# A change to a kernel

A Trainium2 kernel in raw Bass. Each change is traced through the code before it is run; then its result is given, and at the end why.

## The inputs

From the reference program:

~~~python
D_MODEL = 1024
BATCH = 1
SEQ = 512
DEPTH = 2
N_MIXERS = 2
N_GLA = (DEPTH + 1) // 2
N_POOL = DEPTH // 2
EPS = 1e-6
D_FF = 2816
GLA_HEADS = 4
GLA_KD = D_MODEL // 2
GLA_VD = D_MODEL
GLA_DK = GLA_KD // GLA_HEADS
GLA_DV = GLA_VD // GLA_HEADS
GATE_RANK = 16
GATE_TAU = 16.0
CHUNK = 64
POOL_WINDOWS = (2, 4, 8, 16)
POOL_GROUPS = len(POOL_WINDOWS)
POOL_GC = D_MODEL // POOL_GROUPS
MEM_LEN = 256
X_HEADS = 4
X_DH = D_MODEL // X_HEADS
kernel_name = "hybrid_gla_pool_macaron_memxattn"
_drawn_inputs = setup_inputs
def setup_inputs(seed: int = 0) -> dict:
    key = jax.random.key(seed)
    ks = iter(jax.random.split(key, 40))
    def nrm(shape, fan_in):
        return jax.random.normal(next(ks), shape, jnp.float32) * (fan_in ** -0.5)
    def gain(shape):
        return 1.0 + 0.02 * jax.random.normal(next(ks), shape, jnp.float32)
    def small(shape):
        return 0.01 * jax.random.normal(next(ks), shape, jnp.float32)
    D = D_MODEL
    return {
        "x": jax.random.normal(next(ks), (BATCH, SEQ, D), jnp.float32),
        "mem": jax.random.normal(next(ks), (BATCH, MEM_LEN, D), jnp.float32),
        "n_ffn1": gain((DEPTH, D)),
        "ffn1_w_gu": nrm((DEPTH, D, 2 * D_FF), D),
        "ffn1_w_down": nrm((DEPTH, D_FF, D), D_FF),
        "n_mix": gain((DEPTH, D)),
        "gla_w_in": nrm((N_GLA, D, 2 * GLA_KD + 2 * GLA_VD), D),
        "gla_w_g1": nrm((N_GLA, D, GATE_RANK), D),
        "gla_w_g2": nrm((N_GLA, GATE_RANK, GLA_KD), GATE_RANK),
        "gla_b_g": small((N_GLA, GLA_KD)),
        "gla_onorm": gain((N_GLA, GLA_DV)),
        "gla_w_out": nrm((N_GLA, GLA_VD, D), GLA_VD),
        "pool_w": nrm((N_POOL, POOL_GROUPS, POOL_GC, POOL_GC), POOL_GC),
        "pool_b": small((N_POOL, POOL_GROUPS, POOL_GC)),
        "pool_scale": gain((N_POOL, D)),
        "n_xattn": gain((DEPTH, D)),
        "n_mem": gain((DEPTH, D)),
        "x_w_q": nrm((DEPTH, D, D), D),
        "x_w_kv": nrm((DEPTH, D, 2 * D), D),
        "x_w_o": nrm((DEPTH, D, D), D),
        "n_ffn2": gain((DEPTH, D)),
        "ffn2_w_gu": nrm((DEPTH, D, 2 * D_FF), D),
        "ffn2_w_down": nrm((DEPTH, D_FF, D), D_FF),
        "n_final": gain((D,)),
    }
def setup_inputs(seed=0):
    import zlib
    import numpy as np
    out = dict(_drawn_inputs(seed))
    spreads = {}
    factors = {'n_ffn1': 4.032,
     'gla_b_g': 8.0,
     'gla_onorm': 5.109,
     'pool_b': 8.0,
     'pool_scale': 19.359,
     'n_xattn': 8.0,
     'n_mem': 8.0,
     'n_ffn2': 6.351,
     'n_final': 8.442}
    for name, (base, spread) in spreads.items():
        noise = np.random.default_rng([zlib.crc32(name.encode()), seed]).standard_normal(out[name].shape)
        drawn = base * np.exp(spread * noise) if base else spread * noise
        out[name] = __import__('jax').numpy.asarray(drawn.astype(out[name].dtype))
    for name, factor in factors.items():
        out[name] = (out[name] * factor).astype(out[name].dtype)
    return out
~~~

## The kernel

This version passes the check below. Parts that the changes do not touch are left out, as marked.

~~~python
from collections import namedtuple
from contextlib import ExitStack
import concourse.bass as bass
from concourse import mybir
F32 = mybir.dt.float32
F32R = mybir.dt.float32r
I32 = mybir.dt.int32
ALU = mybir.AluOpType
ACT = mybir.ActivationFunctionType
AX_X = mybir.AxisListType.X
P = 128
KB = 1024
def trunk(nc, io, out):
    _, SEQ, D = io.x.shape
    MEM = io.mem.shape[1]
    D_FF = io.ffn1_w_down.shape[1]
    T = SEQ // P
    C = D // P
# ... lines 19 to 23 left out
    TAU = 16.0
# ... lines 25 to 32 left out
    COLS = 256
    assert (SEQ, D, DK, DV, MT, FC) == (512, 1024, P, 2 * P, 2, 22)
    at, slot_end, slot_rows = {}, [], []
    Place = namedtuple("Place", "slot part out")
    placed = {"parts": 0, "outs": 0}
    def place(name, parts, outs, rows=0):
        at[name] = Place(len(slot_end), placed["parts"], placed["outs"])
        placed["parts"] += parts
        placed["outs"] += outs
        if rows:
            slot_end.append(placed["parts"])
            slot_rows.append(rows)
# ... lines 45 to 75 left out
    def place_rest():
        place_ffn(1)
        place_ffn(2)
        place_cross_keys(1)
        for h in range(4):
            place(("xv", 1, h), 2, 2, C)
        place("pool", 8, 8, C)
# ... lines 83 to 89 stand in the diff
    SLOTS = len(slot_end)
    OUTS = placed["outs"]
    LAST = 8
    H_BASE = {0: 0, 1: 8, 2: 16, 3: 24, 4: 32, 6: 40, 7: 48}
    ctx = ExitStack()
    with ctx:
        def sb(name, shape, dt=F32):
            return ctx.enter_context(nc.sbuf_tensor(name, shape, dt))
        def sem(name):
            return ctx.enter_context(nc.semaphore(name))
        x = sb("x", [P, C, SEQ])
        h_hi, h_lo = sb("h_hi", [P, C, SEQ], F32R), sb("h_lo", [P, C, SEQ], F32R)
        raw = sb("raw", [P, 2, C, COLS])
        w_hi, w_lo = sb("w_hi", [P, 2, C, COLS], F32R), sb("w_lo", [P, 2, C, COLS], F32R)
        rms = sb("rms", [P, SEQ])
        rms_tok = sb("rms_tok", [P, T])
        acc = sb("acc", [P, SEQ])
        t = sb("t", [P, 2, SEQ])
        sq = sb("sq", [P, 2, SEQ])
        ident, mask = sb("ident", [P, P]), sb("mask", [P, P])
        mean_d, mean_dv = sb("mean_d", [P, P]), sb("mean_dv", [P, 1])
        eps, idle = sb("eps", [P, 1]), sb("idle", [P, 1])
# ... lines 112 to 124 left out
        NR = sum(r.shape[0] for r in rows)
        cols = sb("cols", [P, NR])
        def col(name, c):
            return cols[:, at_row[name] + c:at_row[name] + c + 1]
        def gain(f, c):
# ... lines 130 to 135 stand in the diff
                    e.enter_context(nc.sbuf_tensor(f"below_{name}", [P, offset // 4], F32))
                return e.enter_context(nc.sbuf_tensor(name, shape, dt))
        x_tok = region("x_tok", 0, [P, T, D])
        vec_rows = region("vec_rows", 88 * KB, [P, P])
        first_rows = region("first_rows", 89 * KB, [P, P])
# ... lines 141 to 147 left out
        S = region("S", 52 * KB, [P, 2, DV])
# ... lines 149 to 181 left out
        y_tok = region("y_tok", 0, [P, T, D])
        ps = ctx.enter_context(nc.psum_tensor("ps", [P, 8, 512], F32))
        names = """first_loaded first_cols_done vec_loaded gates_loaded identity_ready consts_ready mask_ready
# ... lines 185 to 192 left out
                mem_loaded mem_squared mem_root mem_rms_ready mem_scaled mem_transposed m_hi_ready
                m_lo_ready xk_hi_ready xv_hi_ready xq_hi_ready scores_done max_ready neg_max_ready exp_done
                sum_inverted p_ready p_transposed pT_hi_ready pT_lo_ready xo_hi_ready
# ... lines 196 to 220 stand in the diff
            return nc.tensor.matmul(out_ap, left[1], right[0], start=False, stop=last)
        @block.sync
        def _(sp):
            def load_x(g):
                sp.dma_start(x_tok[:, :, g * COLS:(g + 1) * COLS],
                             io.x[0].rearrange("(t p) d -> p t d", p=P)[:, :, g * COLS:(g + 1) * COLS])\
                  .then_inc(x_loaded[g], 16)
            def load(w, split_before, nrows, src):
                if split_before is not None:
                    sp.wait_ge(sig.w_lo_ready, split_before)
                sp.dma_start(raw[:, w % 2, 0:nrows, :], src).then_inc(raw_loaded[w % 2], 16)
            def columns(weight, first_row, nrows, first_col):
                view = weight.rearrange("(k p) n -> p k n", p=P)
                return view[:, first_row:first_row + nrows, bass.ds(first_col, COLS)]
            def load_fixed(name, weight, first_row, nrows, first_col):
                w = at[name].slot
                load(w, w - 1 if w >= 2 else None, nrows, columns(weight, first_row, nrows, first_col))
            def load_ffn(n):
                layer = n // 2
                gu, down = ((io.ffn1_w_gu, io.ffn1_w_down), (io.ffn2_w_gu, io.ffn2_w_down))[n % 2]
# ... lines 241 to 249 stand in the diff
                    load(w0, w0 - 1 + 2 * j, C, columns(gu[layer], 0, C, j * COLS))
                    load(w0 + 1, w0 + 2 * j, C, columns(gu[layer], 0, C, j * COLS + D_FF))
                w0 = at[("down", n, 0, 0)].slot
                with sp.Fori(0, 2) as i:
# ... lines 254 to 264 left out
            def load_cross(i):
                for pair in range(4):
                    load_fixed(("xq", i, pair), io.x_w_q[i], 0, C, pair * COLS)
                if i == 0:
# ... lines 269 to 276 stand in the diff
                    load_fixed(name, io.gla_w_out[0], 0, 4, name[2] * COLS)
                elif name[0] != "c":
                    first = {"Q": 0, "K": D // 2, "V": D, "R": 2 * D}[name[0]]
                    load_fixed(name, io.gla_w_in[0], 0, C, first + int(name[1]) * COLS)
# ... lines 281 to 286 left out
            load_cross_keys(1)
            load_cross_values(1)
            w = at["pool"].slot
# ... lines 290 to 298 stand in the diff
        @block.gpsimd
        def _(pool):
            nc.gpsimd.memset(ident[:], 0.0).then_inc(sig.consts_ready, 1)
            nc.gpsimd.memset(mask[:], 1.0).then_inc(sig.consts_ready, 1)
            nc.gpsimd.memset(mean_d[:], 1.0 / D).then_inc(sig.consts_ready, 1)
            nc.gpsimd.memset(mean_dv[:], 1.0 / DV).then_inc(sig.consts_ready, 1)
            nc.gpsimd.memset(eps[:], EPS).then_inc(sig.consts_ready, 1)
            pool.wait_ge(sig.consts_ready, 5)
            nc.gpsimd.affine_select(out=ident[:], in_=ident[:], compare_op=ALU.not_equal, fill=1.0, base=0,
                                    pattern=[[-1, P]], channel_multiplier=1).then_inc(sig.identity_ready, 1)
# ... lines 309 to 313 left out
            def pool_last_groups():
                nc.gpsimd.memset(sums_last[:, :, :, 0:PAD], 0.0).then_inc(sig.last_window, 1)
                pool.wait_ge(sig.last_window, 1)
                pool.wait_ge(sig.norm_ready, RMS_FEEDS.index(5) + 1)
# ... lines 318 to 320 left out
                for g in (2, 3):
# ... lines 322 to 338 left out
                    nc.gpsimd.tensor_tensor(src[:, :, body], src[:, :, body],
                                            inv_count[:, g, PAD - 1:PAD].unsqueeze(1).broadcast_to([P, 2, SEQ - PAD]),
                                            ALU.mult).then_inc(sig.last_window, 1)
                    windows += 3
                    pool.wait_ge(sig.last_window, windows)
# ... lines 344 to 361 stand in the diff
                row += vec.shape[0]
            add_squares(1)
# ... lines 364 to 370 stand in the diff
              .then_inc(sig.scanmask_ready, 1)
            pool.wait_ge(sig.qin_ready, HEADS)
            pool.wait_ge(sig.decay_ready, HEADS)
# ... lines 374 to 376 left out
            pool.wait_ge(sig.part_done, at[("gu", 1, 0)].part)
# ... lines 378 to 384 left out
        def _(pe):
            def chunk_bank(o):
                if o >= 4:
                    pe.wait_ge(sig.evacuated, o - 3)
                return o % 4
            def weights(s, kk, c):
                cs = slice(c * P, (c + 1) * P)
                return w_hi[:, s, kk, cs], w_lo[:, s, kk, cs]
            def project(name, right, nrows=C, k0=0, feed=None, n=SEQ, middle=None, new=None):
                w = at[name].slot
                pe.wait_ge(sig.w_lo_ready, w + 1)
                if feed is not None:
                    banks = [chunk_bank(at[name].out + c) for c in range(2)]
                    for kk in range(nrows):
                        pe.wait_ge(sig.h_ready, H_BASE[feed] + kk + 1)
                        for c in range(2):
                            last = three_products(ps[:, banks[c], :], weights(w % 2, kk, c),
                                                  (right[0][:, kk, :], right[1][:, kk, :]), kk == 0, kk == nrows - 1)
                            if kk == nrows - 1:
                                last.then_inc(sig.part_done, 1)
                    norm(feed)
                    return
                for c in range(2):
                    bank = chunk_bank(at[name].out + c)
                    for kk in range(nrows):
                        if new is not None and c == 0:
                            pe.wait_ge(new[0], new[1] + kk + 1)
                        last = three_products(ps[:, bank, 0:n], weights(w % 2, kk, c),
                                              (right[0][:, k0 + kk, 0:n], right[1][:, k0 + kk, 0:n]),
                                              kk == 0, kk == nrows - 1)
                    last.then_inc(sig.part_done, 1)
                    if middle is not None and c == 0:
                        middle()
            def project_rows(name, left, tiles, middle=None):
                w = at[name].slot
                pe.wait_ge(sig.w_lo_ready, w + 1)
                for tt in range(tiles):
                    bank = chunk_bank(at[name].out + tt)
                    ts = slice(tt * P, (tt + 1) * P)
                    for kk in range(C):
                        last = three_products(ps[:, bank, 0:COLS], (left[0][:, kk, ts], left[1][:, kk, ts]),
                                              (w_hi[:, w % 2, kk, :], w_lo[:, w % 2, kk, :]), kk == 0, kk == C - 1)
                    last.then_inc(sig.part_done, 1)
# ... lines 428 to 434 stand in the diff
                    last = nc.tensor.matmul(ps[:, 4, :], mean_d[:], acc[:], start=True, stop=True)
                if f in TOK_FEEDS:
# ... lines 437 to 442 stand in the diff
                for tt in range(T):
                    last = nc.tensor.matmul(ps[:, 4, tt * P:(tt + 1) * P], rms_tok[:, tt:tt + 1].broadcast_to([P, P]),
                                            ident[:], start=True, stop=True)
                last.then_inc(sig.rms_spread, 1)
# ... lines 447 to 456 stand in the diff
                        pe.wait_ge(sig.w_lo_ready, w0 + s + 1 + 2 * j)
                        for c in range(2):
                            o = o0 + 2 * s + c
                            pe.wait_ge(sig.evacuated, o - 3 + 4 * j)
# ... lines 461 to 463 left out
                            last.then_inc(sig.part_done, 1)
# ... lines 465 to 467 left out
                with pe.Fori(0, 2) as i:
                    for pair in range(2):
                        for g, (k0, nrows) in enumerate(GROUPS):
                            s = 3 * pair + g
                            pe.wait_ge(sig.w_lo_ready, w0 + s + 1 + 6 * i)
                            pe.wait_ge(sig.mid_ready, FC * n + k0 + nrows)
                            for c in range(2):
                                o = o0 + 2 * pair + c
                                if g == 0:
                                    pe.wait_ge(sig.evacuated, o - 3 + 4 * i)
                                for kk in range(nrows):
                                    last = three_products(ps[:, o % 4, :], weights((w0 + s) % 2, kk, c),
# ... lines 480 to 498 stand in the diff
                    pe.wait_ge(sig.z_biased, HEADS)
                else:
                    pe.wait_ge(sig.s_ready, 7 * h)
                for tt in range(T):
                    ts = slice(tt * P, (tt + 1) * P)
                    nc.tensor.transpose(ps[:, 4, ts], k[:, h % 2, ts], ident[:])
                pe.wait_ge(sig.qk_lo_ready, h + 1)
                for tt in range(T):
                    ts = slice(tt * P, (tt + 1) * P)
# ... lines 508 to 510 left out
            def gla_updates(h):
                pe.wait_ge(sig.kst_lo_ready, h + 1)
                pe.wait_ge(sig.at_ready, h + 1)
                pe.wait_ge(sig.evacuated, at[f"V{h}"].out + T)
                for n in UPDATE_ORDER:
                    if n == UPDATE_ORDER[-1] and h > 0:
                        pe.wait_ge(sig.o_scaled, 2 * h)
                    tt, half = n // 2, n % 2
# ... lines 519 to 523 left out
            def gla_outputs(h):
                pe.wait_ge(sig.at_lo_ready, h + 1)
                pe.wait_ge(sig.qin_lo_ready, h + 1)
                for c in range(2):
                    bank = chunk_bank(at[f"c{h}"].out + c)
                    vs = slice(c * P, (c + 1) * P)
                    for tt in range(T):
                        ts = slice(tt * P, (tt + 1) * P)
# ... lines 532 to 573 left out
            def scores(i, h):
# ... lines 575 to 583 left out
                for tt in range(T):
                    ts = slice(tt * P, (tt + 1) * P)
# ... lines 586 to 614 left out
            def cross(i):
                hh = (h_hi, h_lo)
# ... lines 617 to 649 left out
            def project_cross_out(i, pair):
                name = ("xo", i, pair)
                w = at[name].slot
                pe.wait_ge(sig.w_lo_ready, w + 1)
                for c in range(2):
                    bank = chunk_bank(at[name].out + c)
                    for kk in range(C):
                        if pair == 0 and c == 0 and kk % 2 == 0:
                            pe.wait_ge(sig.evacuated, at[("pv", i, kk // 2)].out + 2)
                        last = three_products(ps[:, bank, :], weights(w % 2, kk, c), (xo_hi[:, kk, :], xo_lo[:, kk, :]),
                                              kk == 0, kk == C - 1)
                    last.then_inc(sig.part_done, 1)
            ffn(0, between=transpose_vectors)
            hh, oo = (h_hi, h_lo), (o_hi, o_lo)
            project("Q0", hh, feed=1)
            pe.wait_ge(sig.g_lo_ready, 1)
            for kk in range(C):
                last = three_products(ps[0:RANK, 6, :], (g1_hi[:, kk, :], g1_lo[:, kk, :]),
                                      (h_hi[:, kk, :], h_lo[:, kk, :]), kk == 0, kk == C - 1)
            last.then_inc(sig.g1_done, 1)
            spread_rms(1)
            project("K0", hh)
# ... lines 672 to 678 stand in the diff
                    .then_inc(sig.z_done, 1)
            project_rows("V0", hh, T)
            project("R0", hh)
# ... lines 682 to 727 left out
            pe.wait_ge(sig.w_lo_ready, w + 1)
            for g in range(4):
                pe.wait_ge(sig.p_lo_ready, g + 1)
                for c in range(2):
# ... lines 732 to 736 left out
                    last.then_inc(sig.part_done, 1)
            cross(1)
            ffn(3)
            for piece in range(2 * T):
                tile, half = piece % T, piece // T
# ... lines 742 to 748 stand in the diff
                    m = 4 * half + c
                    if tile == 0:
                        pe.wait_ge(sig.y_ready, m + 1)
                    last = nc.tensor.transpose(ps[:, OUT_BANK[piece], c * P:(c + 1) * P],
# ... lines 753 to 755 left out
        def _(act):
            def hi_part(out_ap, in_ap, **kw):
                return nc.scalar.activation(out_ap, in_ap, ACT.Copy, **kw)
            def split_hi(s, loaded, done, nrows):
                act.wait_ge(raw_loaded[s], loaded)
                if done is not None:
                    act.wait_ge(sig.part_done, done)
                hi_part(w_hi[:, s, 0:nrows, :], raw[:, s, 0:nrows, :]).then_inc(sig.w_hi_ready, 1)
            def split_next(w):
                if w + 2 < SLOTS:
                    split_hi(w % 2, 16 * ((w + 2) // 2 + 1), slot_end[w], slot_rows[w + 2])
            def feed(f, m):
# ... lines 768 to 778 stand in the diff
                    nc.scalar.activation(rms_tok[:], ps[:, 5, 0:T], ACT.Sqrt, bias=eps[:]).then_inc(sig.tok_root, 1)
# ... lines 780 to 786 stand in the diff
                    for c in range(2):
                        act.wait_ge(sig.evacuated, o0 + c + 1 + 4 * j)
                        nc.scalar.activation(t[:, c, :], t[:, c, :], ACT.Silu).then_inc(sig.silu_done, 1)
                    split_hi(w0 % 2, j * 16 + 16 * ((w0 + 2) // 2 + 1), p0 + 2 + 4 * j, C)
                    for c in range(2):
                        act.wait_ge(sig.evacuated, o0 + c + 3 + 4 * j)
                        hi_part(mid_hi[:, 2 * j + c, :], t[:, c, :]).then_inc(sig.mid_hi_ready, 1)
# ... lines 794 to 799 stand in the diff
                            for m in (2 * pair, 2 * pair + 1):
                                feed(FEED_AFTER[n], m)
                        split_next(at[("down", n, pair, g)].slot)
            def part(name, c):
                act.wait_ge(sig.part_done, at[name].part + c + 1)
                return (at[name].out + c) % 4
# ... lines 806 to 809 left out
            def gates_ln():
                for pair, z in enumerate((u, gate[1])):
                    act.wait_ge(sig.gate_exp, pair + 1)
                    nc.scalar.activation(z[:], z[:], ACT.Ln, bias=1.0).then_inc(sig.gate_ln, 1)
            def decayed_qk(h, meanwhile=None):
# ... lines 815 to 817 left out
                nc.scalar.activation(e[:, 1, :], e[:, 0, :], ACT.Exp, scale=-1.0 / TAU).then_inc(sig.exp_ready, 1)
                nc.scalar.activation(e[:, 0, :], e[:, 0, :], ACT.Exp, scale=1.0 / TAU).then_inc(sig.exp_ready, 1)
# ... lines 820 to 830 left out
            def entering_q(h):
# ... lines 832 to 834 left out
                nc.scalar.activation(decay[:], b[:, h, :].rearrange("p (n c) -> p n c", c=CH)[:, :, CH - 1], ACT.Exp,
                                     scale=1.0 / TAU).then_inc(sig.decay_ready, 1)
# ... lines 837 to 865 left out
            def memory_scale(i):
                act.wait_ge(sig.mem_loaded, 16 * (i + 1))
                junk = (e, t)[i]
                for mt in range(MT):
                    if mt:
                        act.wait_ge(sig.mem_squared, MT * i + mt)
                    nc.scalar.activation(junk[:].rearrange("p a b -> p (a b)"), mem_tok[i][:, mt, :], ACT.Square,
                                         scale=float(D) ** -0.5, accum_out=mem_rms[:, mt:mt + 1])\
# ... lines 874 to 877 left out
                for mt in range(MT):
                    nc.scalar.activation(mem_tok[i][:, mt, :], mem_tok[i][:, mt, :], ACT.Copy,
                                         scale=mem_rms[:, mt:mt + 1]).then_inc(sig.mem_scaled, 1)
            def memory(i):
                for c in range(C):
                    act.wait_ge(sig.mem_transposed, C * i + c // 2 * 2 + 2)
                    hi_part(mem_norm[i][0][:, c, 0:MEM], ps[:, 4 + c // 2, (c % 2) * MEM:(c % 2 + 1) * MEM],
                            scale=col("n_mem", i * C + c)).then_inc(sig.m_hi_ready, 1)
# ... lines 886 to 891 left out
            def pool_output(m):
# ... lines 893 to 897 left out
                nc.scalar.activation(t[:, m % 2, :], ps[:, o % 4, :], ACT.Identity, bias=pool_shift[:, m:m + 1],
                                     scale=col("pool_scale", m)).then_inc(sig.evacuated, 1)
# ... lines 900 to 907 left out
            def softmax(i, h):
                n = HEADS * i + h
                act.wait_ge(sig.neg_max_ready, n + 1)
                for tt in range(T):
                    nc.scalar.activation(p_tok[:, h, tt, :],
                                         ps[:, 4 + 2 * (h % 2) + tt // 2, (tt % 2) * MEM:(tt % 2 + 1) * MEM],
                                         ACT.Exp, bias=sbias[:, tt:tt + 1], scale=rms_tok[:, tt:tt + 1],
                                         accum_out=ssum[:, tt:tt + 1]).then_inc(sig.exp_done, 1)
# ... lines 916 to 951 left out
            def cross(i):
# ... lines 953 to 982 left out
                for pair in range(4):
                    for m in (2 * pair, 2 * pair + 1):
                        feed(4 * i + 3, m)
                    split_next(at[("xo", i, pair)].slot)
            act.dma_start(first_rows[0:2 * C, :], rows[0]).then_inc(sig.first_loaded, 16)
            act.wait_ge(sig.consts_ready, 5)
# ... lines 989 to 998 stand in the diff
            hi_part(g1_hi[:], g1[:]).then_inc(sig.g_hi_ready, 1)
            hi_part(g2_hi[:], g2[:]).then_inc(sig.g_hi_ready, 1)
            split_next(at["Q0"].slot)
            act.wait_ge(sig.gt_ready, 1)
            hi_part(gt_hi[:], gt[:]).then_inc(sig.gt_hi_ready, 1)
# ... lines 1004 to 1082 left out
            norm_roots(LAST)
            for piece in range(1, 2 * T, 2):
                tile, half = piece % T, piece // T
                act.wait_ge(sig.y_transposed, piece + 1)
# ... lines 1087 to 1092 stand in the diff
                return nc.vector.tensor_tensor(out_ap, value, hi.bitcast(F32), ALU.subtract)
            def scaled_lo_part(out_ap, value, scale, hi):
                return nc.vector.scalar_tensor_tensor(out_ap, value, scale, hi.bitcast(F32), ALU.mult, ALU.subtract)
            def split_lo(s, hi_count, nrows):
                dve.wait_ge(sig.w_hi_ready, hi_count)
                lo_part(w_lo[:, s, 0:nrows, :], raw[:, s, 0:nrows, :], w_hi[:, s, 0:nrows, :])\
                    .then_inc(sig.w_lo_ready, 1)
            def split_next(w):
                if w + 2 < SLOTS:
                    split_lo(w % 2, w + 3, slot_rows[w + 2])
            def part(name, c):
                dve.wait_ge(sig.part_done, at[name].part + c + 1)
# ... lines 1105 to 1111 stand in the diff
                    dve.wait_ge(sig.h_hi_ready, H_BASE[f] + m + 1)
                    scaled_lo_part(h_lo[:, m, :], x[:, m, :], gain(f, m), h_hi[:, m, :]).then_inc(sig.h_ready, 1)
            def norm_inverses(f):
                if f in SUM_FEEDS:
                    dve.wait_ge(sig.norm_root, SUM_FEEDS.index(f) + 1)
                    nc.vector.reciprocal(rms[:], rms[:]).then_inc(sig.norm_ready, 1)
                if f in TOK_FEEDS:
                    n = TOK_FEEDS.index(f) + 1
                    dve.wait_ge(sig.tok_root, n)
                    if f in (2, 6):
                        nc.vector.reciprocal(rms_tok[:], rms_tok[:]).then_inc(sig.tok_inverse, 1)
                        dve.wait_ge(sig.tok_inverse, f // 6 + 1)
                        nc.vector.tensor_scalar_mul(rms_tok[:], rms_tok[:], float(DH) ** -0.5)\
                          .then_inc(sig.tok_ready, 1)
                    else:
                        nc.vector.reciprocal(rms_tok[:], rms_tok[:]).then_inc(sig.tok_ready, 1)
                if f in SUM_FEEDS:
                    dve.wait_ge(sig.norm_ready, RMS_FEEDS.index(f) + 1)
                if f in TOK_FEEDS:
                    dve.wait_ge(sig.tok_ready, n)
            def spread_rms(f):
                dve.wait_ge(sig.rms_spread, SPREAD_FEEDS.index(f) + 1)
                nc.vector.tensor_copy(rms[:], ps[:, 4, :]).then_inc(sig.norm_ready, 1)
# ... lines 1135 to 1140 stand in the diff
                    for c in range(2):
                        dve.wait_ge(sig.part_done, p0 + c + 1 + 4 * j)
                        nc.vector.tensor_tensor(t[:, c, :], ps[:, (o0 + c) % 4, :], rms[:], ALU.mult)\
                          .then_inc(sig.evacuated, 1)
                    split_lo(w0 % 2, w0 + 3 + 2 * j, C)
                    for c in range(2):
                        dve.wait_ge(sig.part_done, p0 + c + 3 + 4 * j)
                        dve.wait_ge(sig.silu_done, FC * n + c + 1 + 2 * j)
                        nc.vector.tensor_tensor(t[:, c, :], t[:, c, :], ps[:, (o0 + 2 + c) % 4, :], ALU.mult)\
                          .then_inc(sig.evacuated, 1)
                    for c in range(2):
                        dve.wait_ge(sig.mid_hi_ready, FC * n + c + 1 + 2 * j)
                        lo_part(mid_lo[:, 2 * j + c, :], t[:, c, :], mid_hi[:, 2 * j + c, :]).then_inc(sig.mid_ready, 1)
# ... lines 1154 to 1235 left out
            def states(h):
                dve.wait_ge(sig.decay_ready, h + 1)
                for n in range(NCH - 1):
                    half, tt = n % 2, n // 2
# ... lines 1240 to 1311 left out
            def cross_keys(i, pairs):
                for pair in pairs:
                    for c in range(2):
                        kk = 2 * pair + c
# ... lines 1316 to 1439 left out
            def pooled_lo(g):
# ... lines 1441 to 1446 left out
                lo_part(p_lo[:, gs, :], means[g][:, :, PAD:], p_hi[:, gs, :]).then_inc(sig.p_lo_ready, 1)
            def pool_output(m):
                dve.wait_ge(sig.evacuated, at["pool"].out + m + 1)
                nc.vector.tensor_tensor(x[:, m, :], x[:, m, :], t[:, m % 2, :], ALU.add).then_inc(sig.x_ready, 1)
            def all_columns():
                dve.wait_ge(sig.cols_done, 1)
                nc.vector.tensor_copy(cols[:, 2 * C:], ps[:, 7, 2 * C:NR]).then_inc(sig.cols_ready, 1)
                dve.wait_ge(sig.cols_ready, 2)
                first_b, first_scale = at_row["pool_b"], at_row["pool_scale"]
# ... lines 1456 to 1474 stand in the diff
                dve.wait_ge(sig.g_hi_ready, n + 1)
                lo_part(lo[:], value[:], hi[:]).then_inc(sig.g_lo_ready, 1)
            spread_rms(1)
            query_key("Q0", q, float(DK) ** -0.5)
# ... lines 1479 to 1482 left out
            lo_part(gt_lo[:], gt[:], gt_hi[:]).then_inc(sig.gt_lo_ready, 1)
# ... lines 1484 to 1596 left out
            for piece in range(0, 2 * T, 2):
                tile, half = piece % T, piece // T
# ... lines 1599 to 1601 left out
def kernel(**inputs):
# ... lines 1603 to 1607 left out
    for name, value in inputs.items():
        array = np.ascontiguousarray(value)
        arrays[f"in_{name}"] = array
        io[name] = nc.dram_tensor(f"in_{name}", array.shape, mybir.dt.from_np(array.dtype), kind="ExternalInput").ap()
# ... lines 1612 to 1616 left out
~~~

## The check

Each version is built for the chip and then run in the instruction-level simulator with its race detector on. The run must end, and the outputs must be finite and agree with the reference within bounds. A version can fail by a data race, a semaphore race, a deadlock, NaN or inf, wrong values, a read of memory that it has not written, or a refusal by the build. The simulator fills memory that was never written with NaN and refuses most reads of bytes that still belong to an earlier tile.

## Change 1, to the kernel above

~~~diff
--- before.py
+++ after.py
@@ -83,7 +83,7 @@
         place_cross(1)
         place_ffn(3)
     for m in range(C):
-        place(("in", m), 1, 1)
+        place(("in", m), 1, 0)
     place_ffn(0)
     place_gla()
     place_rest()
@@ -130,6 +130,7 @@
             name, layer = (("n_ffn1", 0), ("n_mix", 0), ("n_xattn", 0), ("n_ffn2", 0), ("n_ffn1", 1), ("n_mix", 1),
                            ("n_xattn", 1), ("n_ffn2", 1), ("n_final", 0))[f]
             return col(name, layer * C + c)
+        sb("phase", [P, 120])
         def region(name, offset, shape, dt=F32):
             with ExitStack() as e:
                 if offset:
@@ -196,25 +197,29 @@
                 pads_zeroed counts_ready shift_ready up_ready window_ready mean_ready
                 up_gained last_up last_window last_mean p_hi_ready p_lo_ready
                 y_ready y_transposed y_out_by_dve y_out_by_act stored
-                tok_inverse tok_ready"""
+                tok_inverse tok_ready
+                first_w_hi first_w_lo x_in_act x_in_dve tok_squared"""
         sig = namedtuple("Semaphores", names)(*[sem(name) for name in names.split()])
         raw_loaded = [sem("raw_loaded_even"), sem("raw_loaded_odd")]
         x_loaded = [sem(f"x_loaded{g}") for g in range(4)]
+        first_w_loaded = [sem(f"first_w_loaded{r}") for r in range(3)]
         block = ctx.enter_context(nc.Block())
         FEED_AFTER = (1, 4, 5, 8)
         X_COUNTED = (1, 4, 5, 6, 8)
-        X_OUT = {0: ("in", 0), 2: ("OUT", 1, 0), 3: ("xo", 0, 0), 7: ("xo", 1, 0)}
+        X_OUT = {2: ("OUT", 1, 0), 3: ("xo", 0, 0), 7: ("xo", 1, 0)}
         def x_final(f, m):
             if f in X_OUT:
                 return sig.evacuated, at[X_OUT[f]].out + m + 1
             return sig.x_ready, C * X_COUNTED.index(f) + m + 1
         RMS_FEEDS = (0, 1, 3, 4, 5, 7)
-        SUM_FEEDS = (0, 3, 4, 7)
-        SPREAD_FEEDS = (1, 5)
-        TOK_FEEDS = (1, 2, 5, 6, LAST)
+        SUM_FEEDS = (3, 4, 7)
+        SPREAD_FEEDS = (0, 1, 5)
+        TOK_FEEDS = (0, 1, 2, 5, 6, LAST)
         UPDATE_ORDER = (0, 2, 1, 3, 4, 6, 5)
         UPDATES_BEFORE = (2, 4, 4, 4, 6, 7, 7)
         OUT_BANK = (4, 6, 7, 0, 1, 2, 3, 4)
+        IN_BANK = (4, 5, 6, 2, 3, 4, 5, 6)
+        FIRST_ROWS = 2
         def three_products(out_ap, left, right, first, last):
             nc.tensor.matmul(out_ap, left[0], right[0], start=first, stop=False)
             nc.tensor.matmul(out_ap, left[0], right[1], start=False, stop=False)
@@ -241,9 +246,11 @@
                 w0 = at[("gu", n, 0)].slot
                 first = 0
                 if n == 0:
-                    load_fixed(("gu", 0, 0), gu[layer], 0, C, 0)
-                    load_x(2)
-                    load_x(3)
+                    for r in range(4):
+                        load_x(r)
+                        part = slice(r * FIRST_ROWS, (r + 1) * FIRST_ROWS)
+                        sp.dma_start(raw[:, 0, part, :], columns(gu[layer], r * FIRST_ROWS, FIRST_ROWS, 0))\
+                          .then_inc(first_w_loaded[r] if r < 3 else raw_loaded[0], 16)
                     load_fixed(("gu", 0, 1), gu[layer], 0, C, D_FF)
                     first = 1
                 with sp.Fori(first, FC // 2) as j:
@@ -269,8 +276,6 @@
                     load_cross_values(0)
                 for pair in range(4):
                     load_fixed(("xo", i, pair), io.x_w_o[i], 0, C, pair * COLS)
-            load_x(0)
-            load_x(1)
             load_ffn(0)
             for name in GLA_ORDER:
                 if name[0] == "OUT":
@@ -290,9 +295,9 @@
             load(w, w - 1, C, io.pool_w[0].rearrange("g (k p) n -> p (g k) n", p=P))
             load_cross(1)
             load_ffn(3)
-            for piece in range(2 * T):
+            for piece in range(0, 2 * T, 2):
                 tile, half = piece % T, piece // T
-                sp.wait_ge((sig.y_out_by_dve, sig.y_out_by_act)[piece % 2], piece // 2 + 1)
+                sp.wait_ge(sig.y_out_by_dve, piece // 2 + 1)
                 sp.dma_start(out[0].rearrange("(t p) d -> p t d", p=P)[:, tile, half * 512:(half + 1) * 512],
                              y_tok[:, tile, half * 512:(half + 1) * 512]).then_inc(sig.stored, 16)
             sp.wait_ge(sig.stored, 2 * T * 16)
@@ -344,18 +349,17 @@
                     nc.gpsimd.tensor_tensor(src[:, :, pad], src[:, :, pad], up[:, 2 * g:2 * g + 2, pad], ALU.subtract)\
                       .then_inc(sig.last_mean, 1)
             def add_squares(f):
-                for m in range(C):
-                    pool.wait_ge(sig.sq_ready, C * f + m + 1)
+                for m in range(C - 1 if f == LAST else C):
+                    pool.wait_ge(sig.sq_ready, C * (f - 1) + m + 1)
                     if m == 0:
-                        if f > 0:
-                            pool.wait_ge(sig.norm_summed, f)
+                        if f > 1:
+                            pool.wait_ge(sig.norm_summed, f - 1)
                         if f == 2:
                             pool.wait_ge(sig.at_lo_ready, HEADS)
                         nc.gpsimd.tensor_copy(acc[:], sq[:, 0, :]).then_inc(sig.sq_added, 1)
                     else:
-                        pool.wait_ge(sig.sq_added, C * f + m)
+                        pool.wait_ge(sig.sq_added, C * (f - 1) + m)
                         nc.gpsimd.tensor_tensor(acc[:], acc[:], sq[:, m % 2, :], ALU.add).then_inc(sig.sq_added, 1)
-            add_squares(0)
             row = 0
             for vec in rows:
                 pool.dma_start(vec_rows[row:row + vec.shape[0], :], vec).then_inc(sig.vec_loaded, 16)
@@ -364,7 +368,7 @@
             pool.wait_ge(sig.part_done, at["Q0"].part)
             pool.dma_start(g1[:], io.gla_w_g1[0].rearrange("(k p) r -> p k r", p=P)).then_inc(sig.gates_loaded, 16)
             pool.dma_start(g2[:], io.gla_w_g2[0]).then_inc(sig.gates_loaded, 16)
-            pool.wait_ge(sig.norm_summed, 2)
+            pool.wait_ge(sig.norm_summed, 1)
             nc.gpsimd.memset(acc[:], 1.0).then_inc(sig.scanmask_ready, 1)
             pool.wait_ge(sig.scanmask_ready, 1)
             nc.gpsimd.memset(acc[:].rearrange("p (n c) -> p n c", c=CH)[:, :, 0:1], 0.0)\
@@ -428,7 +432,7 @@
                     if middle is not None and tt == 1:
                         middle()
             def norm(f):
-                pe.wait_ge(sig.sq_added, C * (f + 1))
+                pe.wait_ge(sig.sq_added, C * f)
                 pe.wait_ge(sig.consts_ready, 5)
                 last = None
                 if f in SUM_FEEDS:
@@ -437,6 +441,15 @@
                     for tt in range(T):
                         last = nc.tensor.matmul(ps[:, 5, tt:tt + 1], acc[:, tt * P:(tt + 1) * P], mean_d[:, 0:1],
                                                 start=True, stop=True)
+                last.then_inc(sig.norm_summed, 1)
+            def last_norm():
+                pe.wait_ge(sig.sq_added, C * LAST - 1)
+                for tt in range(T):
+                    ts = slice(tt * P, (tt + 1) * P)
+                    if tt == 0:
+                        pe.wait_ge(sig.sq_ready, C * LAST)
+                    nc.tensor.matmul(ps[:, 5, tt:tt + 1], acc[:, ts], mean_d[:, 0:1], start=True, stop=False)
+                    last = nc.tensor.matmul(ps[:, 5, tt:tt + 1], sq[:, 1, ts], mean_d[:, 0:1], start=False, stop=True)
                 last.then_inc(sig.norm_summed, 1)
             def spread_rms(f):
                 pe.wait_ge(sig.tok_ready, TOK_FEEDS.index(f) + 1)
@@ -447,10 +460,59 @@
             def transpose_vectors():
                 pe.wait_ge(sig.vec_loaded, 16 * len(rows))
                 nc.tensor.transpose(ps[:, 7, 0:NR], vec_rows[0:NR, :], ident[0:NR, 0:NR]).then_inc(sig.cols_done, 1)
+            def transpose_in(m):
+                if m % 2 == 0:
+                    pe.wait_ge(x_loaded[m // 2], 16)
+                if m >= 5:
+                    pe.wait_ge(sig.h_ready, m - 4)
+                    pe.wait_ge(sig.x_in_act if m == 6 else sig.x_in_dve, m // 6 if m == 6 else (m - 3) // 2)
+                for tt in range(T):
+                    last = nc.tensor.transpose(ps[:, IN_BANK[m], tt * P:(tt + 1) * P],
+                                               x_tok[:, tt, m * P:(m + 1) * P], ident[:])
+                last.then_inc(sig.part_done, 1)
+            def warm(times):
+                for _ in range(times):
+                    nc.tensor.matmul(ps[:, 7, :], mean_d[:], mean_d[:].unsqueeze(1).broadcast_to([P, T, P]),
+                                     start=True, stop=True)
+            def first_project():
+                pe.wait_ge(sig.consts_ready, 5)
+                warm(1)
+                pe.wait_ge(sig.identity_ready, 1)
+                pe.wait_ge(sig.first_loaded, 16)
+                nc.tensor.transpose(ps[:, 7, 0:2 * C], first_rows[0:2 * C, :], ident[0:2 * C, 0:2 * C])\
+                  .then_inc(sig.first_cols_done, 1)
+                transpose_in(0)
+                transpose_in(1)
+                pe.wait_ge(sig.cols_ready, 1)
+                warm(1)
+                for kk in range(C):
+                    pe.wait_ge(sig.h_ready, kk + 1)
+                    if kk % FIRST_ROWS == 0:
+                        if kk < C - FIRST_ROWS:
+                            pe.wait_ge(sig.first_w_lo, kk // FIRST_ROWS + 1)
+                        else:
+                            pe.wait_ge(sig.w_lo_ready, 1)
+                    for c in range(2):
+                        last = three_products(ps[:, c, :], weights(0, kk, c), (h_hi[:, kk, :], h_lo[:, kk, :]),
+                                              kk == 0, kk == C - 1)
+                        if kk == C - 1:
+                            last.then_inc(sig.part_done, 1)
+                    if kk + 2 < C:
+                        transpose_in(kk + 2)
+            def first_spread():
+                pe.wait_ge(sig.x_in_act, 3)
+                pe.wait_ge(sig.h_ready, C)
+                spread_rms(0)
             def ffn(n, between=None):
                 hh = (h_hi, h_lo)
-                for s in range(2):
-                    project(("gu", n, s), hh, feed=(0, 3, 4, 7)[n] if s == 0 else None)
+                if n == 0:
+                    first_project()
+                    pe.wait_ge(sig.x_in_act, 2)
+                    pe.wait_ge(sig.x_in_dve, 3)
+                    project(("gu", 0, 1), hh, middle=first_spread)
+                else:
+                    project(("gu", n, 0), hh, feed=(None, 3, 4, 7)[n])
+                    project(("gu", n, 1), hh)
                 w0, o0 = at[("gu", n, 0)].slot, at[("gu", n, 0)].out
                 with pe.Fori(1, FC // 2) as j:
                     for s in range(2):
@@ -480,19 +542,6 @@
                                                           (mid_hi[:, k0 + kk, :], mid_lo[:, k0 + kk, :]),
                                                           k0 + kk == 0, k0 + kk == FC - 1)
                                 last.then_inc(sig.part_done, 1)
-            pe.wait_ge(sig.identity_ready, 1)
-            for m in range(C):
-                if m == 1:
-                    pe.wait_ge(sig.first_loaded, 16)
-                    nc.tensor.transpose(ps[:, 7, 0:2 * C], first_rows[0:2 * C, :], ident[0:2 * C, 0:2 * C])\
-                      .then_inc(sig.first_cols_done, 1)
-                if m % 2 == 0:
-                    pe.wait_ge(x_loaded[m // 2], 16)
-                bank = chunk_bank(m)
-                for tt in range(T):
-                    last = nc.tensor.transpose(ps[:, bank, tt * P:(tt + 1) * P], x_tok[:, tt, m * P:(m + 1) * P],
-                                               ident[:])
-                last.then_inc(sig.part_done, 1)
             def gla_scores(h):
                 pe.wait_ge(sig.kst_ready, h + 1)
                 if h == 0:
@@ -672,7 +721,7 @@
             pe.wait_ge(sig.g_lo_ready, 2)
             pe.wait_ge(sig.gt_lo_ready, 1)
             pe.wait_ge(sig.norm_ready, 2)
-            pe.wait_ge(sig.tok_ready, 1)
+            pe.wait_ge(sig.tok_ready, TOK_FEEDS.index(1) + 1)
             for h in range(HEADS):
                 hs = slice(h * DK, (h + 1) * DK)
                 three_products(ps[:, 4 + h, :], (g2_hi[:, hs], g2_lo[:, hs]), (gt_hi[:], gt_lo[:]), True, True)\
@@ -742,7 +791,7 @@
                 if piece == 0:
                     pe.wait_ge(sig.evacuated, OUTS)
                 if piece == T:
-                    norm(LAST)
+                    last_norm()
                 if piece == 2 * T - 1:
                     pe.wait_ge(sig.y_out_by_dve, 1)
                 for c in range(4):
@@ -768,11 +817,20 @@
                 act.wait_ge(*x_final(f, m))
                 if f in H_BASE:
                     hi_part(h_hi[:, m, :], x[:, m, :], scale=gain(f, m)).then_inc(sig.h_hi_ready, 1)
-                if C * f + m >= 2:
-                    act.wait_ge(sig.sq_added, C * f + m - 1)
+                if C * (f - 1) + m >= 2:
+                    act.wait_ge(sig.sq_added, C * (f - 1) + m - 1)
                 nc.scalar.activation(sq[:, m % 2, :], x[:, m, :], ACT.Square).then_inc(sig.sq_ready, 1)
+            def first_root():
+                for tt in range(T):
+                    if tt >= 2:
+                        act.wait_ge(sig.tok_squared, tt - 1)
+                    nc.scalar.activation((t, sq)[tt % 2][:].rearrange("p a b -> p (a b)"), x_tok[:, tt, :], ACT.Square,
+                                         scale=float(D) ** -0.5, accum_out=rms_tok[:, tt:tt + 1])\
+                      .then_inc(sig.tok_squared, 1)
+                act.wait_ge(sig.tok_squared, T)
+                nc.scalar.activation(rms_tok[:], rms_tok[:], ACT.Sqrt, bias=eps[:]).then_inc(sig.tok_root, 1)
             def norm_roots(f):
-                act.wait_ge(sig.norm_summed, f + 1)
+                act.wait_ge(sig.norm_summed, f)
                 if f in SUM_FEEDS:
                     nc.scalar.activation(rms[:], ps[:, 4, :], ACT.Sqrt, bias=eps[:]).then_inc(sig.norm_root, 1)
                 if f in TOK_FEEDS:
@@ -780,7 +838,10 @@
             def load_silu():
                 nc.scalar.activation(idle[:], eps[:], ACT.Silu)
             def ffn(n, between=None):
-                norm_roots((0, 3, 4, 7)[n])
+                if n == 0:
+                    first_root()
+                else:
+                    norm_roots((None, 3, 4, 7)[n])
                 load_silu()
                 w0, p0, o0 = at[("gu", n, 0)].slot, at[("gu", n, 0)].part, at[("gu", n, 0)].out
                 with act.Fori(0, FC // 2) as j:
@@ -794,6 +855,8 @@
                     split_hi((w0 + 1) % 2, j * 16 + 16 * ((w0 + 3) // 2 + 1), p0 + 4 + 4 * j, C)
                 if between is not None:
                     between()
+                if n == 3:
+                    nc.scalar.activation(idle[:], eps[:], ACT.Sqrt)
                 for pair in range(C // 2):
                     for g in range(len(GROUPS)):
                         if g == len(GROUPS) - 1:
@@ -989,10 +1052,18 @@
             load_silu()
             act.wait_ge(sig.cols_ready, 1)
             for m in range(C):
-                feed(0, m)
-                if m == 2:
-                    split_hi(0, 16, None, C)
+                act.wait_ge(sig.part_done, at[("in", m)].part + 1)
+                hi_part(h_hi[:, m, :], ps[:, IN_BANK[m], :], scale=gain(0, m)).then_inc(sig.h_hi_ready, 1)
+                if m % FIRST_ROWS == 0:
+                    r = m // FIRST_ROWS
+                    rows_now = slice(m, m + FIRST_ROWS)
+                    act.wait_ge(first_w_loaded[r] if r < 3 else raw_loaded[0], 16)
+                    hi_part(w_hi[:, 0, rows_now, :], raw[:, 0, rows_now, :])\
+                        .then_inc(sig.first_w_hi if r < 3 else sig.w_hi_ready, 1)
+                elif m < C - 1:
+                    hi_part(x[:, m, :], ps[:, IN_BANK[m], :]).then_inc(sig.x_in_act, 1)
             split_hi(1, 16, None, C)
+            hi_part(x[:, C - 1, :], ps[:, IN_BANK[C - 1], :]).then_inc(sig.x_in_act, 1)
             ffn(0)
             norm_roots(1)
             act.wait_ge(sig.gates_loaded, 32)
@@ -1087,6 +1158,9 @@
                 act.wait_ge(sig.tok_ready, len(TOK_FEEDS))
                 nc.scalar.activation(y_tok[:, tile, half * 512:(half + 1) * 512], ps[:, OUT_BANK[piece], :], ACT.Copy,
                                      scale=rms_tok[:, tile:tile + 1]).then_inc(sig.y_out_by_act, 1)
+                act.wait_ge(sig.y_out_by_act, piece // 2 + 1)
+                act.dma_start(out[0].rearrange("(t p) d -> p t d", p=P)[:, tile, half * 512:(half + 1) * 512],
+                              y_tok[:, tile, half * 512:(half + 1) * 512]).then_inc(sig.stored, 16)
         @block.vector
         def _(dve):
             def lo_part(out_ap, value, hi):
@@ -1105,7 +1179,7 @@
                 return (at[name].out + c) % 4
             def feed(f, m):
                 if f == LAST:
-                    dve.wait_ge(sig.sq_ready, C * f + m + 1)
+                    dve.wait_ge(sig.sq_ready, C * (f - 1) + m + 1)
                     dve.wait_ge(*x_final(f, m))
                     nc.vector.tensor_scalar_mul(x[:, m, :], x[:, m, :], gain(f, m)).then_inc(sig.y_ready, 1)
                 elif f in H_BASE:
@@ -1135,6 +1209,8 @@
                 dve.wait_ge(sig.norm_ready, RMS_FEEDS.index(f) + 1)
             def ffn(n, between=None):
                 norm_inverses((0, 3, 4, 7)[n])
+                if n == 0:
+                    spread_rms(0)
                 w0, p0 = at[("gu", n, 0)].slot, at[("gu", n, 0)].part
                 o0 = at[("gu", n, 0)].out
                 with dve.Fori(0, FC // 2) as j:
@@ -1456,19 +1532,27 @@
                 nc.vector.tensor_tensor(pool_shift[:], cols[:, first_b:first_b + C],
                                         cols[:, first_scale:first_scale + C],
                                         ALU.mult).then_inc(sig.shift_ready, 1)
+            dve.wait_ge(sig.first_cols_done, 1)
+            nc.vector.tensor_copy(cols[:, 0:2 * C], ps[:, 7, 0:2 * C]).then_inc(sig.cols_ready, 1)
+            dve.wait_ge(sig.cols_ready, 1)
             for m in range(C):
-                bank = part(("in", m), 0)
-                nc.vector.tensor_copy(x[:, m, :], ps[:, bank, :]).then_inc(sig.evacuated, 1)
-                if m == 0:
-                    dve.wait_ge(sig.first_cols_done, 1)
-                    nc.vector.tensor_copy(cols[:, 0:2 * C], ps[:, 7, 0:2 * C]).then_inc(sig.cols_ready, 1)
-                    dve.wait_ge(sig.cols_ready, 1)
-                else:
-                    feed(0, m - 1)
-                if m == 3:
-                    split_lo(0, 1, C)
-            feed(0, C - 1)
+                dve.wait_ge(sig.h_hi_ready, m + 1)
+                scaled_lo_part(h_lo[:, m, :], ps[:, IN_BANK[m], :], gain(0, m), h_hi[:, m, :]).then_inc(sig.h_ready, 1)
+                if m % FIRST_ROWS == 0:
+                    r = m // FIRST_ROWS
+                    rows_now = slice(m, m + FIRST_ROWS)
+                    if r < 3:
+                        dve.wait_ge(sig.first_w_hi, r + 1)
+                    else:
+                        dve.wait_ge(sig.w_hi_ready, 1)
+                    lo_part(w_lo[:, 0, rows_now, :], raw[:, 0, rows_now, :], w_hi[:, 0, rows_now, :])\
+                        .then_inc(sig.first_w_lo if r < 3 else sig.w_lo_ready, 1)
+                elif m < C - 1:
+                    nc.vector.tensor_copy(x[:, m - 1, :], ps[:, IN_BANK[m - 1], :]).then_inc(sig.x_in_dve, 1)
             split_lo(1, 2, C)
+            nc.vector.tensor_copy(x[:, C - 2, :], ps[:, IN_BANK[C - 2], :]).then_inc(sig.x_in_dve, 1)
+            dve.wait_ge(sig.x_in_act, 4)
+            dve.wait_ge(sig.x_in_dve, 4)
             ffn(0, between=all_columns)
             norm_inverses(1)
             for n, (lo, value, hi) in enumerate(((g1_lo, g1, g1_hi), (g2_lo, g2, g2_hi))):
~~~

### Trace

1. Hunks in order.
- `place(("in", m), 1, 0)`: the "in" parts stay 0..7 and ("gu",0,0).part is 8. Outs drop by 8, so ("gu",0,0).out is 0 and ("gu",0,1).out is 2.
- `sb("phase", [P, 120])`: 480 bytes, shifts the regions.
- New semaphores; `IN_BANK = (4,5,6,2,3,4,5,6)`; feed 0 moves from SUM_FEEDS to TOK_FEEDS and SPREAD_FEEDS.
- SP: x quarters interleave with two-row loads into `raw[:, 0]`; SP stores only the even pieces.
- Pool: `add_squares(0)` removed, counts shift by one feed, LAST adds 7 chunks.
- PE: `norm` count, `last_norm`, `transpose_in`, `warm` (bank 7), `first_project` (banks 0, 1), `first_spread` (bank 4), `tok_ready` index.
- ACT: `feed` counts, `first_root`, idle Sqrt, input loop reading PSUM, stores of the odd pieces.
- DVE: `feed` count, `spread_rms(0)`, input loop reading PSUM.

2. part_done order on PE. `transpose_in(0)` and `(1)` give 1 and 2. Trips kk=0..5 issue `transpose_in(2..7)`, giving 3..8. kk=7 gives 9 and 10, and ("gu",0,1) gives 11 and 12. ACT waits m+1, and DVE's first FFN wait is p0+c+1 = 9, 10 for banks 0, 1. These agree with the placement.

3. Readers of each input bank. The Trainium skill page "PSUM — Partial Sum Buffer" counts any two engines on one bank × quadrant at once as a collision, read against read included. The queue orders are:
- ACT: h0 w0 h1 x1 h2 w1 h3 x3 h4 w2 h5 x5 h6 w3 h7, `split_hi(1)`, x7.
- DVE: l0 wl0 l1 x0 l2 wl1 l3 x2 l4 wl2 l5 x4 l6 wl3 l7, `split_lo(1)`, x6.
- Even m: ACT reads only h_m, and DVE's l_m waits `h_hi_ready` m+1, with x_m later. ACT has finished by then.
- Odd m=1, bank 5: ACT issues `hi_part(h_hi[:, m, :], ps[:, IN_BANK[m], :], ...)` and then `hi_part(x[:, m, :], ps[:, IN_BANK[m], :]).then_inc(sig.x_in_act, 1)` with no wait between them. DVE runs `dve.wait_ge(sig.h_hi_ready, m + 1)` and then `scaled_lo_part(h_lo[:, m, :], ps[:, IN_BANK[m], :], ...)`.
Does anything order x1 against l1? Both are released by h1 finishing. ACT never waits `h_ready` in this loop, and DVE first waits `x_in_act` after the loop. Both read `ps[:, 5, :]` on all 128 partitions, so they overlap.

4. The same pairing recurs at m=3 (bank 2) and m=5 (bank 4). At m=7 (bank 6), x7 follows `split_hi(1, 16, None, C)`, which waits only `raw_loaded[1]`, so x7 is also unordered with l7. That makes four unordered ScalarE/VectorE reads of one bank. The old code had DVE alone reading these banks, and ACT read x from SBUF.

5. Bank reuse by the transposes.
- m=5 writes bank 4 after `h_ready` 1 and `x_in_dve` (5-3)//2 = 1, covering l0 and x0.
- m=6 writes bank 5 after `h_ready` 2 and `x_in_act` 1, covering l1 and x1.
- m=7 writes bank 6 after `h_ready` 3 and `x_in_dve` 2, covering x2.
- Banks 2 and 3 are first used at m=3 and m=4.
Can these waits cycle? x0 follows l1, x1 follows h1, and x2 follows l3, whose transpose is issued at kk=1. All precede the waiting trips kk=3, 4, 5, so there is no deadlock.

6. ("gu",0,1) writes banks 2 and 3 with o<4, so `chunk_bank` gives no wait. Bank 2 is covered by `x_in_act` 2 (x3) and `h_ready` 8. Bank 3 is covered by `x_in_dve` 3 (x4). `first_spread` writes bank 4 after `x_in_act` 3 (x5) and `h_ready` 8. In the PE loop j=1 has o=0 and waits `evacuated` 0-3+4 = 1, which DVE's first evacuation meets.

7. Bank 7. The first `warm` and the transpose are both on PE, and the page cited in step 3 states that matmuls complete in program order. The DVE copy waits `first_cols_done`, and the second `warm` waits `cols_ready` 1. `mean_d` is covered by `consts_ready` 5. The moving operand is 512 fp32 columns, one bank.

8. Weights. `raw_loaded[0]` still gets exactly 16 for slot 0, from r=3. `w_hi_ready` goes to 1 from rows 6..7 and to 2 from slot 1, and `w_lo_ready` follows. The SP reload of `raw[:, 0]` at j=1 waits w0-1+2 = 1, wl3. That follows l6 and `w_hi_ready` 1, with wl0..wl2 earlier on DVE and each dependent on its ACT part. PE waits `first_w_lo` 1, 2, 3 at kk=0, 2, 4, and `w_lo_ready` 1 at kk=6.

9. `first_root`.
- It reads all of `x_tok`. ACT has passed `part_done` 8, and PE waited `x_loaded[3]` before transpose 6.
- Junk targets `t` and `sq` are reused at tt=2 after `tok_squared` 1 and at tt=3 after 2. The Sqrt waits 4.
- DVE's reciprocal waits `tok_root` 1, PE's spread waits `tok_ready` 1, and the DVE copy waits `rms_spread` 1, giving `norm_ready` 1.
- DVE writes `t` only after that chain.
- Mean of squares: scale D^-0.5 squared gives 1/D.
- The `mid` writes that may overlay `x_tok` come after `evacuated` 3. Their offsets are left out.

10. Shifted counts.
- Feed f produces `sq_ready` 8(f-1)+1..8f, and `norm(f)` waits `sq_added` 8f and raises `norm_summed` to f. ACT waits f, and Pool waits f-1 before overwriting `acc`.
- The scanmask wait of 1 is norm(1). Bank 5 for norm(1) was last read at m=6's predecessors long before.
- `tok_ready` for feed 1 is index 1+1 = 2, and `norm_ready` 2 is unchanged. `norm_root` indices follow the new SUM_FEEDS on both sides.
- LAST: `sq_added` reaches 56+7 = 63 = C*LAST-1. ACT's last wait is 56+7-1 = 62. `sq[:, 1]` holds m=7 at `sq_ready` 64.
- In `last_norm` each column's group closes before the next `start=True`, and clearing bits leaves the data in place.

11. Step 10's remark on bank 5 was loose. Its readers are h1, l1 and x1, then for m=6 the bank is 5 again with readers h6, l6 and x6. x6 is `x_in_dve` 4, which DVE waits on before `ffn(0)`, so every later evacuation implies it and norm(1) is ordered. x7 on bank 6 is covered the same way by `dve.wait_ge(sig.x_in_act, 4)`.

12. Stores. ACT waits `y_out_by_act` piece//2+1 before its own DMA, which is legal from the ACT queue. Four stores from SP and four from ACT, at 16 each, give 128 = 2*T*16, which only the full set reaches. The writes of `idle` repeat on ACT with many semaphore-waited ACT instructions between them. The SBUF total cannot be formed from the printed lines, and growth is 480 bytes.

13. Weighing. Counts, write-after-read hazards and deadlock all close on quoted waits. The open fault is steps 3 and 4: x1 on ACT and l1 on DVE read bank 5 with no semaphore between them. It is unordered on every schedule and is met in the first microseconds, before any other candidate. The remaining doubt is whether the detector flags a read against a read, which the Trainium skill does not say. The forecast is a PSUM bank conflict reported as a data race.

Verdict before the run: it fails with a data race (chance of passing: 42 in 100).

### Result

The version failed with a data race.

~~~text
PsumBankConflict: PSUM bank conflict (core 0): DVE READ(ps) and the earlier Activation READ(ps) both use PSUM bank 5, partitions 0-31, and nothing orders them: the earlier instruction is Activation instruction #6 and engine DVE is only synchronized with Activation instructions through #5.
Prior Instruction I-6959 : ACT Activation out=[dt.float32@x_set+512:[[4096, 128], [1, 512]]] in=[dt.float32@ps_set+2560:[[4096, 128], [1, 512]], 0, 1, 0] func=ActivationFunctionType.Copy  update:S[x_in_act]++1
Current Instruction I-8301 : DVE TensorScalarPtr wait:S[h_hi_ready]>=2 out=[dt.float32r@h_lo_set+512:[[4096, 128], [1, 512]]] in=[dt.float32@ps_set+2560:[[4096, 128], [1, 512]], dt.float32@cols_set+1:[[110, 128], [1, 1]], dt.float32@h_hi_set+512:[[4096, 128], [1, 512]]] op0=AluOpType.mult reverse0=False op1=AluOpType.subtract reverse1=False apply_transpose=False is_tensor_scalar_addr=False is_scalar_tensor_tensor=True is_tensor_tensor_scan=False negate_second_output=False  update:S[h_ready]++1
  Fi
~~~

## Trying a fix

Step 3 found it: I-6959 is x1, I-8301 is l1, and `ps_set+2560` is 5 × 512, bank 5; `h_hi_ready` 2 covers only h1. ACT needs `h_ready` m + 1 before x1, x3 and x5, and `h_ready` 8 before x7 (step 4).

~~~diff
--- before.py
+++ after.py
@@ -1062,6 +1062,8 @@
                         .then_inc(sig.first_w_hi if r < 3 else sig.w_hi_ready, 1)
                 elif m < C - 1:
+                    act.wait_ge(sig.h_ready, m + 1)
                     hi_part(x[:, m, :], ps[:, IN_BANK[m], :]).then_inc(sig.x_in_act, 1)
             split_hi(1, 16, None, C)
+            act.wait_ge(sig.h_ready, C)
             hi_part(x[:, C - 1, :], ps[:, IN_BANK[C - 1], :]).then_inc(sig.x_in_act, 1)
             ffn(0)
~~~

Each odd x copy now starts after DVE's read of its bank, and no later DVE read touches that bank before PE refills it. Deadlock is the new risk: l_m needs only h_m and weight parts that ACT issued before x_m, so no wait cycles. No counts or space change. What remains is a fault hidden behind the early stop, in the shifted counts or in left-out lines; a pass is likelier. Chance of passing: 85 in 100.

The patched version passed the check.

The run confirms that the shifted counts hold with these waits and that no deadlock arises; the patched version was not run on a chip. The try's "l_m needs only h_m and weight parts" left something out: h_m also needs PE's transpose of chunk m, and the transpose of chunk 6 waits for x1, which now waits for l1. That chain ends, since of PE's transposes l1 needs only that of `first_rows` and those of chunks 0 and 1, all of which PE issues before its product loop. The waits cure the fault by ordering each pair. Since h2, h4 and h6 stand directly behind x1, x3 and x5 on ACT, they now also come after DVE's l1, l3 and l5. By the printed code, holding l1, l3, l5 and l7 for `x_in_act` would order the same pairs the other way round, with `h_ready` raised after those copies; that was not run. The run did not test the four orderings apart.

## Why change 1 failed

The rule comes from the Trainium skill page "PSUM — Partial Sum Buffer": two engines on one bank × quadrant at once collide, read against read included.

Before the change, DVE alone read the input banks, and ACT took its input from `x` in SBUF after `evacuated`.

A chip would be harmed where the reads overlap: that page gives `PSUM_COLLISION`, status 1004, and mostly wrong data for colliding readers (not run).

The trace in hindsight. The forecast was right, and step 3 decided it. Step 4's repeats on banks 2, 4 and 6 recount correctly, and the patched version orders them too. Step 4's "DVE alone reading these banks" is inexact: the old inputs went through `chunk_bank(m)`, banks 0 to 3. Step 10's "last read at m=6's predecessors" is false: m=6 itself uses bank 5, as step 11 corrected. The result settles step 13's doubt: the detector flags read against read. Step 9 (`mid` over `x_tok`) and step 12 (SBUF total) rested on left-out lines and said so.

To carry over. When two engines use one PSUM bank, list every read and write of that bank by each of them. For each pair on different engines that shares a 32-partition quadrant, reads against reads included, check that semaphore waits together with queue order keep the two apart. Include a second access issued after the instruction whose increment releases the other engine.
